# ScalarE sum-of-squares passes for the token norms: ordering successive writes of shared scratch output

A Trainium2 kernel in raw Bass, reviewed for correctness before it was run.

## The reference

~~~python
import math
import jax, jax.numpy as jnp
from jax import lax
import numpy as np
D_MODEL = 2048
BATCH = 1
SEQ = 256
DEPTH = 1
DEC_BATCH = 1
DEC_SEQ = 256
PAST_LEN = 128
HEAD_DIM = 128
NA_HEADS = 8
GQA_Q_HEADS = 8
GQA_KV_HEADS = 2
GRID_W = 64
NA_ROWS_MAX = 8
NA_COLS = 16
NA_QCOL_BLOCK = 16
NA_KCOL_BLOCK = NA_QCOL_BLOCK + NA_COLS
Q_BLOCK = 128
ROPE_THETA = 10000.0
PLE_DIM = 256
D_FF = -(-8 * D_MODEL // (3 * 256)) * 256
RMS_EPS = 1e-6
NEG_INF = -1e30
NA_WIDTH = NA_HEADS * HEAD_DIM
GQA_Q_WIDTH = GQA_Q_HEADS * HEAD_DIM
GQA_KV_WIDTH = GQA_KV_HEADS * HEAD_DIM
IN_COLS = 3 * NA_WIDTH + GQA_Q_WIDTH + 2 * GQA_KV_WIDTH + 2 * D_MODEL
kernel_name = "hybrid_natten_gqa_sandwich_encoder"
def rmsnorm(x, g):
    xf = x.astype(jnp.float32)
    y = xf * lax.rsqrt(jnp.mean(xf * xf, axis=-1, keepdims=True) + RMS_EPS)
    return (y * g.astype(jnp.float32)).astype(x.dtype)
def neighbourhood_attention(q, k, v, rpb):
    B, S, H, Dh = q.shape
    rows = S // GRID_W
    kh = min(NA_ROWS_MAX, rows)
    n_cb = GRID_W // NA_QCOL_BLOCK
    scale = 1.0 / math.sqrt(Dh)
    qc = np.arange(GRID_W).reshape(n_cb, NA_QCOL_BLOCK)
    cs = np.clip(qc - NA_COLS // 2, 0, GRID_W - NA_COLS)
    kc0 = np.clip(np.arange(n_cb) * NA_QCOL_BLOCK - NA_COLS // 2, 0, GRID_W - NA_KCOL_BLOCK)
    kc = kc0[:, None] + np.arange(NA_KCOL_BLOCK)
    col_ok = (kc[:, None, :] >= cs[..., None]) & (kc[:, None, :] < cs[..., None] + NA_COLS)
    dc_idx = np.clip(kc[:, None, :] - qc[..., None], -(NA_COLS - 1), NA_COLS - 1) + NA_COLS - 1
    col_bias = rpb.astype(jnp.float32)[:, :, dc_idx]
    col_ok = jnp.asarray(col_ok)[None, None, :, :, None, :]
    qg = q.reshape(B, rows, n_cb, NA_QCOL_BLOCK, H, Dh)
    kg = k.reshape(B, rows, GRID_W, H, Dh)[:, :, kc]
    vg = v.reshape(B, rows, GRID_W, H, Dh)[:, :, kc]
    def row_step(r):
        rs = jnp.clip(r - kh // 2, 0, rows - kh)
        q_r = lax.dynamic_index_in_dim(qg, r, axis=1, keepdims=False)
        k_r = lax.dynamic_slice_in_dim(kg, rs, kh, axis=1)
        v_r = lax.dynamic_slice_in_dim(vg, rs, kh, axis=1)
        s = jnp.einsum('bjqhd,bijkhd->bhjqik', q_r, k_r,
                       preferred_element_type=jnp.float32) * scale
        dr_idx = rs + jnp.arange(kh) - r + NA_ROWS_MAX - 1
        bias = jnp.take(col_bias, dr_idx, axis=1).transpose(0, 2, 3, 1, 4)
        s = jnp.where(col_ok, s + bias[None], NEG_INF)
        pr = jax.nn.softmax(s, axis=(-2, -1))
        return jnp.einsum('bhjqik,bijkhd->bjqhd', pr.astype(v.dtype), v_r)
    out = lax.map(row_step, jnp.arange(rows))
    return out.transpose(1, 0, 2, 3, 4, 5).reshape(B, S, H * Dh)
def axial_rope(x):
    S = x.shape[1]
    t = jnp.arange(S)
    half = x.shape[-1] // 2
    inv_freq = ROPE_THETA ** (-jnp.arange(0, half, 2, dtype=jnp.float32) / half)
    xf = x.astype(jnp.float32)
    def rot(xs, pos):
        ang = pos.astype(jnp.float32)[:, None] * inv_freq[None, :]
        cos = jnp.concatenate([jnp.cos(ang), jnp.cos(ang)], axis=-1)[None, :, None, :]
        sin = jnp.concatenate([jnp.sin(ang), jnp.sin(ang)], axis=-1)[None, :, None, :]
        x1, x2 = jnp.split(xs, 2, axis=-1)
        return xs * cos + jnp.concatenate([-x2, x1], axis=-1) * sin
    y = jnp.concatenate([rot(xf[..., :half], t // GRID_W), rot(xf[..., half:], t % GRID_W)], axis=-1)
    return y.astype(x.dtype)
def gqa_attention(q, k, v):
    B, S, Hq, Dh = q.shape
    Hkv = k.shape[2]
    G = Hq // Hkv
    nb = S // Q_BLOCK
    scale = 1.0 / math.sqrt(Dh)
    qb = q.reshape(B, nb, Q_BLOCK, Hkv, G, Dh).transpose(1, 0, 2, 3, 4, 5)
    def block(q_blk):
        s = jnp.einsum('bqhgd,bkhd->bhgqk', q_blk, k, preferred_element_type=jnp.float32) * scale
        pr = jax.nn.softmax(s, axis=-1)
        return jnp.einsum('bhgqk,bkhd->bqhgd', pr.astype(v.dtype), v)
    o = lax.map(block, qb)
    return o.transpose(1, 0, 2, 3, 4, 5).reshape(B, S, Hq * Dh)
def encoder_layer(h, p_l, g_pre_mix, w_in, rpb, g_q, g_k, w_branch_a, w_branch_b, w_out,
                  g_post_mix, g_pre_ffn, w_ffn_in, w_ffn_out, g_post_ffn, w_ple, w_ple_gate, g_ple):
    B, S, _ = h.shape
    xn = rmsnorm(h, g_pre_mix)
    proj = xn @ w_in
    offs = np.cumsum([NA_WIDTH, NA_WIDTH, NA_WIDTH, GQA_Q_WIDTH, GQA_KV_WIDTH, GQA_KV_WIDTH, D_MODEL])
    qa, ka, va, qb, kb, vb, gate_a, gate_b = jnp.split(proj, offs, axis=-1)
    qa = qa.reshape(B, S, NA_HEADS, HEAD_DIM)
    ka = ka.reshape(B, S, NA_HEADS, HEAD_DIM)
    va = va.reshape(B, S, NA_HEADS, HEAD_DIM)
    qb = axial_rope(rmsnorm(qb.reshape(B, S, GQA_Q_HEADS, HEAD_DIM), g_q))
    kb = axial_rope(rmsnorm(kb.reshape(B, S, GQA_KV_HEADS, HEAD_DIM), g_k))
    vb = vb.reshape(B, S, GQA_KV_HEADS, HEAD_DIM)
    ya = neighbourhood_attention(qa, ka, va, rpb) @ w_branch_a
    yb = gqa_attention(qb, kb, vb) @ w_branch_b
    mix = (jax.nn.sigmoid(gate_a) * ya + jax.nn.sigmoid(gate_b) * yb) @ w_out
    h = h + rmsnorm(mix, g_post_mix)
    gu = rmsnorm(h, g_pre_ffn) @ w_ffn_in
    g, u = jnp.split(gu, 2, axis=-1)
    h = h + rmsnorm((jax.nn.silu(g) * u) @ w_ffn_out, g_post_ffn)
    e = p_l @ w_ple
    h = h + rmsnorm(jax.nn.sigmoid(h @ w_ple_gate) * e, g_ple)
    return h
def setup_inputs(seed: int = 0) -> dict:
    key = jax.random.key(seed)
    ks = jax.random.split(key, 24)
    f32 = jnp.float32
    def w(k, shape, fan_in):
        return jax.random.normal(k, shape, f32) * fan_in ** -0.5
    def gain(k, shape):
        return 1.0 + 0.1 * jax.random.normal(k, shape, f32)
    return {
        "x_prompt": jax.random.normal(ks[0], (BATCH, SEQ, D_MODEL), f32),
        "x_sample": jax.random.normal(ks[1], (DEC_BATCH, DEC_SEQ, D_MODEL), f32),
        "p_prompt": jax.random.normal(ks[2], (DEPTH, BATCH, SEQ, PLE_DIM), f32),
        "p_sample": jax.random.normal(ks[3], (DEPTH, DEC_BATCH, DEC_SEQ, PLE_DIM), f32),
        "g_pre_mix": gain(ks[4], (DEPTH, D_MODEL)),
        "w_in": w(ks[5], (DEPTH, D_MODEL, IN_COLS), D_MODEL),
        "rpb": 0.1 * jax.random.normal(ks[6], (DEPTH, NA_HEADS, 2 * NA_ROWS_MAX - 1, 2 * NA_COLS - 1), f32),
        "g_q": gain(ks[7], (DEPTH, HEAD_DIM)),
        "g_k": gain(ks[8], (DEPTH, HEAD_DIM)),
        "w_branch_a": w(ks[9], (DEPTH, NA_WIDTH, D_MODEL), NA_WIDTH),
        "w_branch_b": w(ks[10], (DEPTH, GQA_Q_WIDTH, D_MODEL), GQA_Q_WIDTH),
        "w_out": w(ks[11], (DEPTH, D_MODEL, D_MODEL), D_MODEL),
        "g_post_mix": gain(ks[12], (DEPTH, D_MODEL)),
        "g_pre_ffn": gain(ks[13], (DEPTH, D_MODEL)),
        "w_ffn_in": w(ks[14], (DEPTH, D_MODEL, 2 * D_FF), D_MODEL),
        "w_ffn_out": w(ks[15], (DEPTH, D_FF, D_MODEL), D_FF),
        "g_post_ffn": gain(ks[16], (DEPTH, D_MODEL)),
        "w_ple": w(ks[17], (DEPTH, PLE_DIM, D_MODEL), PLE_DIM),
        "w_ple_gate": w(ks[18], (DEPTH, D_MODEL, D_MODEL), D_MODEL),
        "g_ple": gain(ks[19], (DEPTH, D_MODEL)),
    }
def reference(x_prompt, x_sample, p_prompt, p_sample, g_pre_mix, w_in, rpb, g_q, g_k,
              w_branch_a, w_branch_b, w_out, g_post_mix, g_pre_ffn, w_ffn_in, w_ffn_out,
              g_post_ffn, w_ple, w_ple_gate, g_ple):
    h_p = x_prompt
    h_s = x_sample
    for i in range(DEPTH):
        lw = (g_pre_mix[i], w_in[i], rpb[i], g_q[i], g_k[i], w_branch_a[i], w_branch_b[i], w_out[i],
              g_post_mix[i], g_pre_ffn[i], w_ffn_in[i], w_ffn_out[i], g_post_ffn[i],
              w_ple[i], w_ple_gate[i], g_ple[i])
        h_p = encoder_layer(h_p, p_prompt[i], *lw)
        h_s = encoder_layer(h_s, p_sample[i], *lw)
    y_prompt = h_p
    y_sample = h_s
    return (y_prompt, y_sample)
_drawn_inputs = setup_inputs
def setup_inputs(seed=0):
    import zlib
    import numpy as np
    out = dict(_drawn_inputs(seed))
    spreads = {}
    factors = {}
    for name, (base, spread) in spreads.items():
        noise = np.random.default_rng([zlib.crc32(name.encode()), seed]).standard_normal(out[name].shape)
        drawn = base * np.exp(spread * noise) if base else spread * noise
        out[name] = __import__('jax').numpy.asarray(drawn.astype(out[name].dtype))
    for name, factor in factors.items():
        out[name] = (out[name] * factor).astype(out[name].dtype)
    return out
~~~

## The kernel before

This version failed with a data race:

~~~text
RaceCondition: Single-core race (core 0)
WRITE(junk_115) without proper synchronization with prior op WRITE(junk_115) which is Activation instruction #455, but this WRITE is only synchronized with Activation instructions through #452.
Prior Instruction I-1692 : ACT Activation wait:S[block_done]>=1 out=[dt.float32@junk_115_set:[[512, 128], [1, 512]], dt.float32@ssq_126_set:[[48, 128], [1, 1]]] in=[dt.float32@bank_set+2048:[[4096, 128], [1, 512]], 0, 1, 0] func=ActivationFunctionType.Square  update:S[squared]++1
Current Instruction I-1694 : ACT Activation wait:S[block_done]>=2 out=[dt.float32@junk_115_set:[[512, 128], [1, 512]], dt.float32@ssq_126_set+4:[[48, 128], [1, 1]]] in=[dt.float32@bank_set+2560:[[4096, 128], [1, 512]], 0, 1, 0] func=ActivationFunctionType.Square  update:S[squared]++1
~~~

Parts that the change does not touch are left out, as marked.

~~~python
from contextlib import ExitStack
import numpy as np
import concourse.bass as bass
from concourse import mybir
F32 = mybir.dt.float32
F32R = mybir.dt.float32r
ALU = mybir.AluOpType
ACT = mybir.ActivationFunctionType
AX_X = mybir.AxisListType.X
P = 128
T = 512
GROUPS = 2
S = T // GROUPS
TT = T // P
D = 2048
KT = D // P
DH = 128
HEADS = 8
KV = 2
PER_KV = HEADS // KV
GRID = 64
NA_COLS = 16
NA_ROWS_MAX = 8
DF = 5632
FT = DF // P
CH = 4
CHUNKS = FT // CH
PLE = 256
EPS = 1e-6
SCALE = DH ** -0.5
NEG = -1e30
HALF = 8
PADC = 128
E_ROWS = 6
C_QA, C_KA, C_VA = 0, HEADS * DH, 2 * HEADS * DH
C_QB = 3 * HEADS * DH
C_KB = C_QB + HEADS * DH
C_VB = C_KB + KV * DH
C_GA = C_VB + KV * DH
C_GB = C_GA + D
HEAD_UNITS = 8
GROUP_UNITS = 2 + PER_KV * HEAD_UNITS
N_BRANCH = KV * GROUP_UNITS
N_OUT = N_BRANCH + KT
N_EMBED_A = N_OUT + KT
N_FFN = N_EMBED_A + 1
IN_UNITS, OUT_UNITS = 2 * CH, KT // 4
CHUNK_UNITS = IN_UNITS + OUT_UNITS
N_EMBED_B = N_FFN + CHUNKS * CHUNK_UNITS
N_PLE = N_EMBED_B + 1
NORM_FFN_IN = 1 + KV * (1 + PER_KV)
MIX, FFN, PLE_N = range(3)
G_PRE, G_POST, G_FFN, G_PFFN, G_PLE = range(5)
B_SCORE, B_PT, B_NORM, B_MISC = 2, 4, 6, 7
FB = D // T
WIDE_BANKS = (4, 0, 4, 0)
IN_BANKS = (0, 1, 2, 3, 4, 5, 6, 7)
OUT_BANKS = (0, 4, 0, 4)
TURN_A_BANKS = (4, 5, 6, 7, 2, 3)
TURN_B_BANKS = (0, 1, 2, 3)
TURN_A_AFTER = (4, 4, 4, 4, 8, 8)
TURN_B_AFTER = (12, 12, 12, 12)
BLOCK_ENDS = (*(N_OUT + 4 * f + 3 for f in range(FB)), N_EMBED_B - 1, *(N_PLE + 4 * f + 3 for f in range(FB)))
B_H_NORM = 7
LAG = 5
X_SQ_BY_ACT = 12
X_PARTS = ((0, 1), (1, 4), (4, 8), (8, 12), (12, 16))
BIAS_PARTS = HEADS * E_ROWS * GRID // T
# ... lines 69 to 92 left out
def build(nc, xT, x_tok, pT, gains, gain_rows, gains_qk, w_in, rpb, w_branch_a, w_branch_b, w_out, w_ffn_in, w_ffn_out,
          w_ple, w_ple_gate, rope_cos, rope_sin, rope_rot, flip, col_mask, ident, y):
    ctx = ExitStack()
    with ctx:
        KB = 1024
        R_X = 16512
        R_Q = R_X + 64 * KB
        R_O = R_Q + 64 * KB
        R_W = R_O + 32 * KB
        R_S = R_W + 40 * KB
# ... lines 103 to 187 left out
        bank = ctx.enter_context(nc.psum_tensor("bank", [P, 8, T], F32))
        gate_dram = nc.dram_tensor("gate_dram", [KT, 2, P, T], F32, kind="Internal")
        embed_dram = nc.dram_tensor("embed_dram", [2, P, TT, T], F32, kind="Internal")
        pad_dram = nc.dram_tensor("pad_dram", [HEADS * (2 * NA_ROWS_MAX - 1), PADC], F32, kind="Internal")
        def sem(name):
            return ctx.enter_context(nc.semaphore(name))
# ... lines 194 to 282 left out
        block_done = sem("block_done")
        squared = sem("squared")
        gained = sem("gained")
        nat_summed = sem("nat_summed")
# ... lines 287 to 291 left out
        resid_lo_ready = sem("resid_lo_ready")
        h_squared = sem("h_squared")
        embed_half = sem("embed_half")
        embed_read = sem("embed_read")
# ... lines 296 to 380 left out
                    gain_landed[i], 16)
            for kq in range(2):
                fetch_wide(N_OUT + kq, wo_v, kq, 0)
            sp.wait_ge(mix_lo_ready, KT)
            spread_gain(MIX, gain_post)
            sp.dma_start(p_f[:], p_v).then_inc(p_landed, 16)
            for i in range(2, FB * 4):
                fetch_wide(N_OUT + i, wo_v, i % 4, i // 4)
                if i in (4, 6, 8, 10):
                    t = (i - 4) // 2
                    sp.dma_start(resid[:, t], x_tok_v[:, t]).then_inc(resid_landed, 16)
            def fetch_embed(n, first):
                for half in range(2):
                    fetch(n, half, wp_v[:, :, (first + 4 * half) * P:(first + 4 * half + 4) * P], 2)
            def fetch_in(n, f):
                for i in range(CH):
                    fetch_tall(n + 2 * i, wi_v, f * P + i * P)
                    fetch_tall(n + 2 * i + 1, wi_v, f * P + (DF + i * P))
            def fetch_out(n, f, u):
                for half in range(2):
                    fetch(n + u, half, wf_v[:, bass.ds(f + 2 * half, 2), u * 4 * P:(u + 1) * 4 * P], 2)
            fetch_embed(N_EMBED_A, 0)
            fetch_in(N_FFN, 0)
            with sp.Fori(1, CHUNKS) as c:
                n = c * CHUNK_UNITS + (N_FFN - OUT_UNITS)
                for u in range(OUT_UNITS):
                    fetch_out(n, c * CH - CH, u)
                fetch_in(n + OUT_UNITS, c * CH)
            for u in range(OUT_UNITS):
                fetch_out(N_EMBED_B - OUT_UNITS, FT - CH, u)
                if u == 1:
                    sp.wait_ge(hid_lo_ready, FT)
                    spread_gain(FFN, gain_ffn)
            fetch_embed(N_EMBED_B, 8)
            for kq in range(2):
                fetch_wide(N_PLE + kq, wg_v, kq, 0)
            sp.wait_ge(unit_done, N_EMBED_B + 1)
            spread_gain(PLE_N, gain_ple)
            sp.wait_ge(embed_stored, 32)
            sp.wait_ge(h_ready, TT * FB + 2 * TT)
            for f in range(2):
                sp.dma_start(sums[:, :, f], embed_dram.ap()[f]).then_inc(embed_landed, 16)
            for i in range(2, FB * 4):
                fetch_wide(N_PLE + i, wg_v, i % 4, i // 4)
            for t in range(TT):
                for i in range(2):
                    sp.wait_ge(y_ready, TT * t + 2 * i + 2)
                    sp.dma_start(y_v[:, t, 2 * i:2 * i + 2], resid[:, t, 2 * i:2 * i + 2]).then_inc(y_stored, 16)
            sp.wait_ge(y_stored, 16 * 2 * TT)
        @block.gpsimd
        def _(pool):
            def root(q):
                pool.wait_ge(norm_var, q + 1)
                nc.gpsimd.tensor_tensor(rs[:], var[:], minus_half[:], ALU.pow).then_inc(norm_root, 1)
            nc.gpsimd.memset(rpb_pad[:], 0.0).then_inc(pad_set, 1)
            nc.gpsimd.memset(ones[:], 1.0).then_inc(ones_set, 1)
            nc.gpsimd.memset(minus_half[:], -0.5).then_inc(ones_set, 1)
            for k in range(X_SQ_BY_ACT):
                for i, (first, _) in enumerate(X_PARTS):
                    if k == first:
                        pool.wait_ge(x_landed[i], 16)
                nc.gpsimd.tensor_tensor(x_sq[:, k], x_f[:, k], x_f[:, k], ALU.mult).then_inc(x_sq_p, 1)
            pool.wait_ge(ones_set, 2)
            root(0)
            with pool.Fori(1, NORM_FFN_IN) as q:
                root(q)
            def root_t(which, t0, t1, count):
                pool.wait_ge(nat_var, count)
                nc.gpsimd.tensor_tensor(rs_t[:, which, t0:t1], var_t[:, which, t0:t1], minus_half[:, t0:t1],
                                        ALU.pow).then_inc(nat_root, 1)
            root_t(MIX, 0, TT, 1)
            pool.wait_ge(h_ready, TT * FB)
            nc.gpsimd.memset(sums[:], 0.0).then_inc(sums_zero, 1)
            root(NORM_FFN_IN)
            root_t(FFN, 0, TT, 2)
            for t in range(TT):
                root_t(PLE_N, t, t + 1, 3 + t)
        @block.scalar
        def _(act):
            def split_hi(n, par, half, free=True):
                act.wait_ge(raw_landed[half], 16 * n + 16)
                nc.scalar.copy(w_hi[:, 2 * par + half], w_raw[:, half]).then_inc(hi_ready, 1)
            def next_hi(n, par):
                act.wait_ge(unit_done, n + 1)
                for half in range(2):
                    split_hi(n + 2, par, half)
            act.dma_start(g_t[:], gains).then_inc(gains_landed, 16)
            act.dma_start(gqk_t[:], gains_qk).then_inc(gains_landed, 16)
            act.wait_ge(pad_set, 1)
            act.dma_start(rpb_pad[:, 48:48 + 2 * NA_COLS - 1], rpb).then_inc(rpb_landed, 16)
            act.wait_ge(ones_set, 2)
            nc.scalar.copy(psum_p[:, 0], minus_half[:]).then_inc(warmed, 1)
            act.wait_ge(warmed, 1)
            act.wait_ge(gains_landed, 32)
            def x_hi(k):
                for i, (first, _) in enumerate(X_PARTS):
                    if k == first:
                        act.wait_ge(x_landed[i], 16)
                nc.scalar.activation(act_hi[:, k], x_f[:, k], ACT.Identity,
                                     scale=g_t[:, G_PRE, k:k + 1]).then_inc(x_hi_ready, 1)
            split_hi(0, 0, 0)
            for k in range(KT):
                x_hi(k)
                if k == HALF - 3:
                    split_hi(0, 0, 1)
                    act.wait_ge(rpb_landed, 16)
                    act.dma_start(pad_dram.ap(), rpb_pad[:]).then_inc(pad_stored, 16)
            split_hi(1, 1, 0)
            for k in range(X_SQ_BY_ACT, KT):
                nc.scalar.activation(x_sq_last[:, k - X_SQ_BY_ACT], x_f[:, k], ACT.Square).then_inc(x_sq_s, 1)
            split_hi(1, 1, 1)
            act.wait_ge(pad_stored, 16)
            rows = 2 * NA_ROWS_MAX - 1
            for h in range(HEADS):
                for rl in range(2):
                    first = (h * rows + NA_ROWS_MAX - 1 - 2 - rl) * PADC
                    act.dma_start(bias_flipped[rl * GRID:(rl + 1) * GRID, h],
                                  bass.AP(pad_dram, first, [[1, GRID], [PADC, E_ROWS], [1, GRID]])).then_inc(
                                      table_landed, 16)
            act.wait_ge(const_landed, 48)
            nc.scalar.copy(rot_t[:], rot_f[:]).then_inc(rot_ready, 1)
            def head_norm_inputs(n, g):
                act.wait_ge(unit_read, n + 2)
                nc.scalar.activation(qk_sq[:], qk_raw[:], ACT.Square).then_inc(qk_sq_ready, 1)
                nc.scalar.activation(qk_hi[:], qk_raw[:], ACT.Identity,
                                     scale=gqk_t[:, g:g + 1]).then_inc(qk_hi_ready, 1)
            def rope_high(e, dst):
                act.wait_ge(rope_done, e + 1)
                nc.scalar.copy(dst[:], rope_c[:]).then_inc(rope_hi_ready, 1)
            def na_high(n, dst):
                act.wait_ge(unit_read, n + 2)
                nc.scalar.copy(dst[:], qkv_f[:]).then_inc(na_hi_ready, 1)
            def exps(ready, value, src, which, scale, done):
                act.wait_ge(ready, value)
                for t in range(TT):
                    ins = nc.scalar.activation(probs[:, t], src[:, t], ACT.Exp, bias=neg_top[:, which, t:t + 1],
                                               scale=scale, accum_out=psum_p[:, which, t:t + 1])
                    ins.then_inc(done, 1)
            def evacuate_pT(ready, value, done):
                act.wait_ge(ready, value)
                for g in range(GROUPS):
                    nc.scalar.copy(probs_T_hi[:, g].rearrange("p a b -> p (a b)"), bank[:, B_PT + g]).then_inc(done, 1)
            def store_gate(n, slot, m, which):
                act.wait_ge(unit_read, n + 2)
                act.dma_start(gate_dram.ap()[bass.ds(m, 1), which].rearrange("m p t -> p (m t)"),
                              gate_out[:, slot]).then_inc(gate_stored[slot], 16)
            scores = bank[:, B_SCORE:B_SCORE + 2].rearrange("p g (q s) -> p (g q) s", q=2)
            def head(j, r, last):
                n0 = j * GROUP_UNITS
                n = r * HEAD_UNITS + (n0 + 2)
                hd = r + j * PER_KV
                next_hi(n, 0)
                head_norm_inputs(n, 0)
                next_hi(n + 1, 1)
                na_high(n + 1, ka_hi)
                rope_high(r + (j * (PER_KV + 1) + 1), q_hi)
                next_hi(n + 2, 0)
                na_high(n + 2, qa_hi)
                exps(neg_top_b, hd + 1, scores, 0, SCALE, exp_b)
                next_hi(n + 3, 1)
                evacuate_pT(turned_b, hd + 1, pT_hi_b)
                exps(neg_top_a, hd + 1, na_scores, 1, 1.0, exp_a)
                next_hi(n + 4, 0)
                store_gate(n + 4, 0, r * 2 + 2 * j * PER_KV, 0)
                act.wait_ge(va_turned, hd + 1)
                nc.scalar.copy(va_tok_hi[:].rearrange("p a b -> p (a b)"), bank[:, B_NORM]).then_inc(va_hi_ready, 1)
                next_hi(n + 5, 1)
                store_gate(n + 5, 1, r * 2 + (2 * j * PER_KV + 1), 0)
                evacuate_pT(turned_a, hd + 1, pT_hi_a)
                next_hi(n + 6, 0)
                store_gate(n + 6, 0, r * 2 + 2 * j * PER_KV, 1)
                if last:
                    act.wait_ge(head_a_read, HEADS)
                    for k in range(KT):
                        nc.scalar.copy(head_hi[:, k], head_f[:, k]).then_inc(head_hi_ready, 1)
                act.wait_ge(unit_done, n + 8)
                store_gate(n + 7, 1, r * 2 + (2 * j * PER_KV + 1), 1)
                next_hi(n + 7, 1)
            for j in range(KV):
                n0 = j * GROUP_UNITS
                next_hi(n0, 0)
                head_norm_inputs(n0, 1)
                next_hi(n0 + 1, 1)
                rope_high(j * (PER_KV + 1), k_hi)
                act.wait_ge(vb_turned, j + 1)
                nc.scalar.copy(vb_tok_hi[:].rearrange("p a b -> p (a b)"), bank[:, B_PT]).then_inc(vb_hi_ready, 1)
                rolled = PER_KV - (j == KV - 1)
                with act.Fori(0, rolled) as r:
                    head(j, r, False)
            head(KV - 1, PER_KV - 1, True)
            with act.Fori(0, KT // 2) as i:
                for slot in range(2):
                    n = i * 2 + (N_BRANCH + slot)
                    act.wait_ge(gate_landed[slot], i * 16 + 16)
                    nc.scalar.activation(gate_in[:, slot], gate_in[:, slot], ACT.Sigmoid).then_inc(gates_open, 1)
                    next_hi(n, slot)
                    act.wait_ge(mixed, i * 2 + (slot + 1))
                    nc.scalar.copy(act_hi[:, bass.ds(i * 2 + slot, 1)], mix_a[:].rearrange(
                        "p (a t) -> p a t", a=1)).then_inc(mix_hi_ready, 1)
            def square_sum(src, which, t, fb):
                nc.scalar.activation(junk[:], src, ACT.Square,
                                     accum_out=ssq[:, which, t, fb:fb + 1]).then_inc(squared, 1)
            def square_banks(fb):
                for t in range(TT):
                    wait_block(act, fb, t)
                    square_sum(bank[:, WIDE_BANKS[fb] + t], MIX, t, fb)
            for fb in range(FB):
                for kq in range(4):
                    n = N_OUT + 4 * fb + kq
                    if kq == 3 and fb == FB - 1:
                        act.wait_ge(p_landed, 16)
                        nc.scalar.copy(p_hi[:], p_f[:]).then_inc(p_hi_ready, 1)
                        square_banks(fb)
                        next_hi(n, n % 2)
                    else:
                        next_hi(n, n % 2)
                        if kq == 3:
                            square_banks(fb)
            def embed_part(which, part, banks):
                if part:
                    act.wait_ge(unit_done, (N_EMBED_A, N_EMBED_B)[which] + 1)
                else:
                    act.wait_ge(embed_half, which + 1)
                for t in range(TT):
                    nc.scalar.copy(embed[:, part, t], bank[:, banks + t]).then_inc(embed_read, 1)
            def high(which, k, banks):
                act.wait_ge(turned_h, which * KT + k + 1)
                src = bank[:, banks[k % len(banks)]]
                if which == 0:
                    nc.scalar.activation(act_hi[:, k], src, ACT.Identity,
                                         scale=g_t[:, G_FFN, k:k + 1]).then_inc(resid_hi_ready, 1)
                else:
                    nc.scalar.copy(act_hi[:, k], src).then_inc(resid_hi_ready, 1)
            def square_h(t):
                act.wait_ge(h_ready, TT * FB)
                nc.scalar.activation(sums[:, 0].rearrange("p f c -> p (f c)"),
                                     resid[:, t].rearrange("p f c -> p (f c)"), ACT.Square,
                                     accum_out=ssq_h[:, t:t + 1]).then_inc(h_squared, 1)
            act.wait_ge(gained, TT * FB)
            embed_part(0, 0, 4)
            for k in range(KT):
                high(0, k, TURN_A_BANKS)
                if k == 1:
                    act.wait_ge(unit_done, N_EMBED_A + 1)
                    split_hi(N_EMBED_A + 2, N_EMBED_A % 2, 0)
                    embed_part(0, 1, 0)
                if k == 4:
                    split_hi(N_EMBED_A + 2, N_EMBED_A % 2, 1)
                if k in (10, 13):
                    square_h(k // 13)
            act.wait_ge(embed_read, 2 * TT)
            for f in range(2):
                act.dma_start(embed_dram.ap()[f], embed[:, f]).then_inc(embed_stored, 16)
            def ffn_in(n, f, first=False):
                for i in range(CH):
                    par = (N_FFN + 2 * i) % 2
                    next_hi(n + 2 * i, par)
                    ahead = first and i == 0
                    if ahead:
                        act.wait_ge(unit_done, n + 2)
                        split_hi(n + 3, 1 - par, 0)
                        split_hi(n + 3, 1 - par, 1)
                    if ahead:
                        square_h(2)
                        square_h(3)
                    act.wait_ge(ffn_read, n + (2 * i + 1 - N_FFN))
                    nc.scalar.activation(tmp[:, 0], tmp[:, 0], ACT.Silu).then_inc(silu_ready, 1)
                    if not ahead:
                        act.wait_ge(unit_done, n + 2 * i + 2)
                        split_hi(n + 2 * i + 3, 1 - par, 0)
                    if ahead:
                        act.wait_ge(embed_stored, 32)
                    act.wait_ge(hid_ready, f + i + 1)
                    nc.scalar.copy(hid_hi[:, i], sq[:, 0]).then_inc(hid_hi_ready, 1)
                    if not ahead:
                        split_hi(n + 2 * i + 3, 1 - par, 1)
            def ffn_out(n):
                for u in range(OUT_UNITS):
                    next_hi(n + u, (N_FFN + u) % 2)
            ffn_in(N_FFN, 0, True)
            with act.Fori(1, CHUNKS) as c:
                n = c * CHUNK_UNITS + (N_FFN - OUT_UNITS)
                ffn_out(n)
                ffn_in(n + OUT_UNITS, c * CH)
            for u in range(OUT_UNITS):
                n = N_EMBED_B - OUT_UNITS + u
                if u < OUT_UNITS - 1:
                    next_hi(n, n % 2)
                for t in range(TT):
                    if u < OUT_UNITS - 1:
                        act.wait_ge(ffn_read, n + 1 - N_FFN)
                    else:
                        act.wait_ge(summed, t + 1)
                    square_sum(sums[:, t, u], FFN, t, u)
                if u == OUT_UNITS - 1:
                    next_hi(n, n % 2)
            embed_part(1, 0, 0)
            for k in range(KT):
                high(1, k, TURN_B_BANKS)
                if k == 1:
                    act.wait_ge(unit_done, N_EMBED_B + 1)
                    split_hi(N_PLE + 1, (N_PLE + 1) % 2, 0)
                    embed_part(1, 1, 4)
                if k == 2:
                    split_hi(N_PLE + 1, (N_PLE + 1) % 2, 1)
                if k in (7, 11, 15):
                    next_hi(N_PLE + k // 4 - 1, (N_PLE + k // 4 - 1) % 2)
            def sigmoid(fb, t):
                wait_block(act, FB + 1 + fb, t)
                if TT * fb + t >= 2:
                    act.wait_ge(gated_ready, TT * fb + t - 1)
                nc.scalar.activation(sig[:, t % 2], bank[:, WIDE_BANKS[fb] + t], ACT.Sigmoid).then_inc(sig_ready, 1)
            def square_gated(fb, t):
                act.wait_ge(gated_ready, TT * fb + t + 1)
                square_sum(gated[:, t % 2], PLE_N, t, fb)
            act.wait_ge(gained, 2 * TT * FB)
            for fb in range(FB):
                for kq in range(4):
                    n = N_PLE + 4 * fb + kq
                    if N_PLE + 3 <= n < N_PLE + 4 * FB - 2:
                        next_hi(n, n % 2)
                sigmoid(fb, 0)
                for t in range(1, TT):
                    sigmoid(fb, t)
                    square_gated(fb, t - 1)
                square_gated(fb, TT - 1)
        @block.vector
        def _(dve):
            def split_lo(n, par, half):
                dve.wait_ge(hi_ready, 2 * n + half + 1)
                nc.vector.tensor_tensor(w_lo[:, 2 * par + half], w_raw[:, half],
                                        w_hi[:, 2 * par + half].bitcast(F32), ALU.subtract).then_inc(lo_ready, 1)
            def next_lo(n, par):
                for half in range(2):
                    split_lo(n + 2, par, half)
            def mean_square(q, width, src_bank):
                dve.wait_ge(norm_summed, q + 1)
                nc.vector.tensor_scalar(var[:], bank[:, src_bank, 0:TT], 1.0 / width, EPS, ALU.mult,
                                        ALU.add).then_inc(norm_var, 1)
            def diagonal(q, first=False):
                dve.wait_ge(norm_root, q + 1)
                if not first:
                    dve.wait_ge(norm_spread, q)
                nc.vector.tensor_tensor(diag[:], ident_t[:].unsqueeze(1).to_broadcast([P, TT, P]),
                                        rs[:].unsqueeze(2).to_broadcast([P, TT, P]), ALU.mult).then_inc(norm_diag, 1)
            def evacuate(n, par, dst):
                dve.wait_ge(unit_done, n + 1)
                nc.vector.tensor_tensor(dst, bank[:, par], rstd[:], ALU.mult).then_inc(unit_read, 1)
            nc.vector.memset(top[:], 0.0).then_inc(lo_ready, 1)
            nc.vector.memset(neg_top[:], 0.0).then_inc(lo_ready, 1)
            nc.vector.memset(inv_p[:], 0.0).then_inc(unit_read, 1)
            dve.wait_ge(gains_landed, 32)
            def x_lo(k):
                dve.wait_ge(x_hi_ready, k + 1)
                nc.vector.scalar_tensor_tensor(act_lo[:, k], x_f[:, k], g_t[:, G_PRE, k:k + 1],
                                               act_hi[:, k].bitcast(F32), ALU.mult, ALU.subtract).then_inc(x_lo_ready, 1)
            split_lo(0, 0, 0)
            for k in range(KT):
                x_lo(k)
                if k == HALF - 2:
                    split_lo(0, 0, 1)
            split_lo(1, 1, 0)
            split_lo(1, 1, 1)
            dve.wait_ge(x_sq_p, 8)
            nc.vector.tensor_tensor(x_sq[:, 0:4], x_sq[:, 0:4], x_sq[:, 4:8], ALU.add).then_inc(x_sq_added, 1)
            dve.wait_ge(x_sq_p, 12)
            dve.wait_ge(x_sq_added, 1)
            nc.vector.tensor_tensor(x_sq[:, 0:4], x_sq[:, 0:4], x_sq[:, 8:12], ALU.add).then_inc(x_sq_added, 1)
            dve.wait_ge(x_sq_s, 4)
            dve.wait_ge(x_sq_added, 2)
            nc.vector.tensor_tensor(x_sq[:, 0:4], x_sq[:, 0:4], x_sq_last[:], ALU.add).then_inc(x_sq_added, 1)
            dve.wait_ge(x_sq_added, 3)
            nc.vector.tensor_tensor(x_sq[:, 0:2], x_sq[:, 0:2], x_sq[:, 2:4], ALU.add).then_inc(x_sq_added, 1)
            dve.wait_ge(x_sq_added, 4)
            nc.vector.tensor_tensor(sq_sum[:], x_sq[:, 0], x_sq[:, 1], ALU.add).then_inc(x_sq_added, 1)
            split_lo(2, 0, 0)
            def bias_parts(first, end):
                dve.wait_ge(mask_landed, 32)
                for i in range(first, end):
                    dve.wait_ge(flipped, i + 1)
                    nc.vector.tensor_tensor(
                        bias[:].rearrange("p h e c -> p (h e) c")[:, 8 * i:8 * i + 8],
                        bank[:, B_SCORE + i % 4].rearrange("p (a c) -> p a c", c=GRID),
                        mask_t[:].unsqueeze(1).to_broadcast([P, 8, GRID]), ALU.add).then_inc(bias_read, 1)
            mean_square(0, D, B_NORM)
            split_lo(2, 0, 1)
            dve.wait_ge(ident_landed, 16)
            diagonal(0, True)
            bias_parts(0, 1)
            dve.wait_ge(norm_spread, 1)
            nc.vector.tensor_copy(rstd[:], bank[:, B_NORM]).then_inc(rstd_ready, 1)
            dve.wait_ge(rstd_ready, 1)
            def low_part(e, g):
                dve.wait_ge(qk_hi_ready, e + 1)
                nc.vector.scalar_tensor_tensor(qk_lo[:], qk_raw[:], gqk_t[:, g:g + 1], qk_hi[:].bitcast(F32),
                                               ALU.mult, ALU.subtract).then_inc(qk_lo_ready, 1)
            def na_low(value, hi, lo):
                dve.wait_ge(na_hi_ready, value)
                nc.vector.tensor_tensor(lo[:], qkv_f[:], hi[:].bitcast(F32), ALU.subtract).then_inc(na_lo_ready, 1)
            def rope(e, q, g, hi, lo):
                mean_square(q, DH, B_NORM)
                dve.wait_ge(qk_rotated, e + 1)
                nc.vector.tensor_tensor(rope_s[:], bank[:, B_MISC], sin_t[:], ALU.mult).then_inc(rope_s_ready, 1)
                diagonal(q)
                nc.vector.scalar_tensor_tensor(rope_c[:], qk_raw[:], gqk_t[:, g:g + 1], cos_t[:],
                                               ALU.mult, ALU.mult).then_inc(rope_c_ready, 1)
                dve.wait_ge(rope_c_ready, e + 1)
                nc.vector.tensor_tensor(rope_c[:], rope_c[:], rope_s[:], ALU.add).then_inc(rope_added, 1)
                dve.wait_ge(rope_added, e + 1)
                dve.wait_ge(norm_spread, q + 1)
                nc.vector.tensor_tensor(rope_c[:], rope_c[:], bank[:, B_NORM], ALU.mult).then_inc(rope_done, 1)
                dve.wait_ge(rope_hi_ready, e + 1)
                nc.vector.tensor_tensor(lo[:], rope_c[:], hi[:].bitcast(F32), ALU.subtract).then_inc(rope_lo_ready, 1)
            def low_of_bank(hi_sem, value, lo, hi, b, done):
                dve.wait_ge(hi_sem, value)
                nc.vector.tensor_tensor(lo.rearrange("p a b -> p (a b)"), bank[:, b],
                                        hi.bitcast(F32).rearrange("p a b -> p (a b)"), ALU.subtract).then_inc(done, 1)
            def low_pT(hi_sem, hd, done):
                for g in range(GROUPS):
                    low_of_bank(hi_sem, hd * 2 + (g + 1), probs_T_lo[:, g], probs_T_hi[:, g], B_PT + g, done)
            def normalise(exp_sem, value, which, inv_sem, done):
                dve.wait_ge(exp_sem, value * TT)
                nc.vector.reciprocal(inv_p[:, which], psum_p[:, which]).then_inc(inv_sem, 1)
                dve.wait_ge(inv_sem, value)
                for t in range(TT):
                    nc.vector.tensor_scalar(probs[:, t], probs[:, t], inv_p[:, which, t:t + 1], None,
                                            ALU.mult).then_inc(done, 1)
            def head_low(k):
                dve.wait_ge(head_hi_ready, k + 1)
                nc.vector.tensor_tensor(head_lo[:, k], head_f[:, k], head_hi[:, k].bitcast(F32),
                                        ALU.subtract).then_inc(head_lo_ready, 1)
            scores = bank[:, B_SCORE:B_SCORE + 2].rearrange("p g (q s) -> p (g q) s", q=2)
            def head(j, r, last):
                n0 = j * GROUP_UNITS
                e0 = j * (PER_KV + 1)
                n = r * HEAD_UNITS + (n0 + 2)
# ... lines 817 to 932 left out
            def token_var(which, t0, t1, squares, count):
                dve.wait_ge(squared, squares)
                nc.vector.tensor_reduce(ssq_t[:, which, t0:t1], ssq[:, which, t0:t1], AX_X, ALU.add).then_inc(nat_summed, 1)
                dve.wait_ge(nat_summed, count)
# ... lines 937 to 971 left out
            next_lo(N_FFN + 1, (N_FFN + 1) % 2)
            dve.wait_ge(h_squared, TT)
            nc.vector.tensor_scalar(var[:], ssq_h[:], 1.0 / D, EPS, ALU.mult, ALU.add).then_inc(norm_var, 1)
            diagonal(NORM_FFN_IN)
# ... lines 976 to 1012 left out
            for u in range(OUT_UNITS):
                n = N_EMBED_B - OUT_UNITS + u
                if u < OUT_UNITS - 1:
# ... lines 1016 to 1021 left out
                    for t in range(TT):
                        dve.wait_ge(squared, TT * FB + TT * u + t + 1)
                        gain(sums[:, t, u], FFN, t, u, gain_ffn)
                else:
                    for t in range(TT):
                        wait_block(dve, FB, t)
                        add_block(u, t).then_inc(summed, 1)
                        if t:
                            dve.wait_ge(squared, TT * FB + TT * u + t)
                            gain(sums[:, t - 1, u], FFN, t - 1, u, gain_ffn)
                    dve.wait_ge(squared, 2 * TT * FB)
                    gain(sums[:, TT - 1, u], FFN, TT - 1, u, gain_ffn)
            next_lo(N_EMBED_B - 1, (N_EMBED_B - 1) % 2)
# ... lines 1035 to 1039 left out
            def gate_block(fb, t):
                i = TT * fb + t
                dve.wait_ge(sig_ready, i + 1)
                if i >= 2:
                    dve.wait_ge(squared, 2 * TT * FB + i - 1)
                    dve.wait_ge(gained, 2 * TT * FB + i - 1)
                e = sums[:, t, fb] if fb < 2 else embed[:, fb - 2, t]
# ... lines 1047 to 1069 left out
        def _(pe):
# ... lines 1071 to 1256 left out
            for fb in range(FB):
                if fb == 1:
                    pe.wait_ge(unit_read, N_OUT + 1)
                if fb > 1:
                    pe.wait_ge(gained, TT * (fb - 1))
                    pe.wait_ge(squared, TT * (fb - 1))
                for kq in range(4):
                    wide_unit(N_OUT + 4 * fb + kq, WIDE_BANKS[fb], kq,
# ... lines 1265 to 1284 left out
            def banks_read(count):
                pe.wait_ge(gained, count)
                pe.wait_ge(squared, count)
            pe.wait_ge(p_lo_ready, 1)
            embed_unit(N_EMBED_A, ((4, lambda: banks_read(3 * TT)), (0, lambda: banks_read(4 * TT))))
# ... lines 1290 to 1370 left out
def kernel(x_prompt, x_sample, p_prompt, p_sample, g_pre_mix, w_in, rpb, g_q, g_k, w_branch_a, w_branch_b,
# ... lines 1372 to 1397 left out
    aps = {name: nc.dram_tensor(name, a.shape, mybir.dt.from_np(a.dtype), kind="ExternalInput").ap()
           for name, a in feeds.items()}
    aps["y"] = nc.dram_tensor("y", (T, D), F32, kind="ExternalOutput").ap()
# ... lines 1401 to 1404 left out
~~~

## The change

The three sandwich norms and the pre-FFN norm take their sums of squares on ScalarE with `ACT.Square` and `accum_out`, and the elementwise result goes to scratch that nobody reads. The change makes each pass wait for the previous pass to finish before it writes the same scratch again. `square_sum` waits on `squared` at its own running index, and `square_h` waits on `h_squared` at `t`. Both semaphores already exist, so no new one is needed.

~~~diff
--- before.py
+++ after.py
@@ -577,8 +577,10 @@
                     act.wait_ge(mixed, i * 2 + (slot + 1))
                     nc.scalar.copy(act_hi[:, bass.ds(i * 2 + slot, 1)], mix_a[:].rearrange(
                         "p (a t) -> p a t", a=1)).then_inc(mix_hi_ready, 1)
             def square_sum(src, which, t, fb):
+                if which or fb or t:
+                    act.wait_ge(squared, (which * FB + fb) * TT + t)
                 nc.scalar.activation(junk[:], src, ACT.Square,
                                      accum_out=ssq[:, which, t, fb:fb + 1]).then_inc(squared, 1)
             def square_banks(fb):
                 for t in range(TT):
@@ -612,8 +614,10 @@
                 else:
                     nc.scalar.copy(act_hi[:, k], src).then_inc(resid_hi_ready, 1)
             def square_h(t):
                 act.wait_ge(h_ready, TT * FB)
+                if t:
+                    act.wait_ge(h_squared, t)
                 nc.scalar.activation(sums[:, 0].rearrange("p f c -> p (f c)"),
                                      resid[:, t].rearrange("p f c -> p (f c)"), ACT.Square,
                                      accum_out=ssq_h[:, t:t + 1]).then_inc(h_squared, 1)
             act.wait_ge(gained, TT * FB)
~~~

## The check

The check is the build for the chip, then a run in the instruction-level simulator with its race detector on. The run must end, and the outputs must be finite and agree with the reference within bounds. The ways it can end:

A. it passes
B. a data race: two accesses to the same memory (SBUF, PSUM or DRAM) that nothing orders, a PSUM bank conflict among them
C. a semaphore race: a wait that different increments can meet, or an increment or clear that is not ordered with a wait and can change what the wait sees
D. deadlock or hang: instructions wait on each other for ever, whether the build finds the cycle, the simulator stops, or the run times out
E. NaN or inf turns up in an output or on the way
F. wrong values: finite, but they differ from the reference by more than the check allows
G. a read of memory that was never written or still holds another tile's data, or an access out of bounds
H. the build refuses the kernel: no space, an operand or instruction that the hardware rules do not allow, or a check of the builder such as low-precision accumulation
I. the chip stops the program with an error

## The review, before the run

**Reported race, `junk`.** `FB = 4` and `TT = 4`, so the new wait value is `(which * 4 + fb) * 4 + t`.
- MIX runs `fb` then `t` and waits for 1..15; the first call is exempt.
- FFN runs `u` then `t` and waits for 16..31.
- PLE runs `square_gated` in the order t = 0, 1, 2, 3 inside each `fb` and waits for 32..47.

In each case the value equals the number of earlier `square_sum` calls, and every call adds one. The wait is therefore exact and cannot block on a later instruction. In the shown code only `square_sum` increments `squared`. This closes the reported write-after-write.

**`ssq`.** Each call writes its own element `[which, t, fb]`. `token_var` waits on `squared` before reducing. Safe.

**PSUM banks in the output projection.** For `fb` > 1, PE waits for `gained` and `squared` at `TT * (fb - 1)`. That gives 4 before banks 4–7 are rewritten and 8 before banks 0–3. `embed_unit` waits for 12 and then 16. Safe.

**`sig` and `gated`.** `sigmoid` waits for `gated_ready` at i-1. `gate_block` waits for `squared` at 32+i-1, which is the square of block i-2. Two slots suffice.

**Order in the first FFN chunk.** ACT issues `split_hi(n + 3, ...)` before `square_h(2)` and `square_h(3)`. DVE needs those high parts for `next_lo(N_FFN + 1, ...)`, after which it waits for `h_squared` at `TT`. No cycle is visible there.

**`square_h` among its own calls.** All four calls write `sums[:, 0]`. The new `act.wait_ge(h_squared, t)` orders call t after call t-1. Safe between ACT and ACT.

**`sums[:, 0]` against Pool: least trust.** `sums` has a second writer at the same point. After `root_t(MIX, 0, TT, 1)`, Pool runs:

`pool.wait_ge(h_ready, TT * FB)`
`nc.gpsimd.memset(sums[:], 0.0).then_inc(sums_zero, 1)`

`square_h` begins with `act.wait_ge(h_ready, TT * FB)` and then writes `sums[:, 0]`. Both engines are released by the same value, 16, and both write token tile 0 of `sums`.

What could order them? ACT's stream from `act.wait_ge(gained, TT * FB)` to `square_h(0)` at k = 10 is fully shown. It waits on `gained`, `embed_half`, `turned_h`, `unit_done`, `raw_landed` and `h_ready`, and never on `sums_zero`. In the other direction, the memset precedes `root(NORM_FFN_IN)`, so Pool has not yet met anything derived from `h_squared`.

An indirect order would need PE or DVE to wait on `sums_zero` before the tenth or so turn of `h`. Those lines are hidden, but turning `resid` has no use for a cleared accumulator. The natural consumer is DVE before its first FFN accumulation, which comes later. The Trainium skill's big-picture page says engines are independent and synchronise only through semaphores, so elapsed time proves nothing.

The values look wrong as well. The FFN accumulation in a rolled loop appears to need `sums` at zero. If the memset lands first, squares of `resid` remain in tile 0. If it lands last, the result is right only by luck. The scratch pass should finish before the clear, for example with Pool waiting for `h_squared` at `TT`, or it should use another buffer.

The previous run stopped in the MIX squares, before this code, so its report says nothing about this pair. With `junk` fixed, execution reaches `square_h(0)`, and the detector should report two unsynchronised writes of `sums`.

**Numerics and build.** The change adds only waits, with no new operand or shape.

Chances: A 7%, B 82%, C 1%, D 3%, E 1%, F 4%, G 1%, H 1%, I 0%.

Forecast: B

## The result

The version failed with a data race.

~~~text
PsumBankConflict: PSUM bank conflict (core 0): DVE READ(bank) and the earlier Activation READ(bank) both use PSUM bank 4, partitions 0-31, and nothing orders them: the earlier instruction is Activation instruction #455 and engine DVE is only synchronized with Activation instructions through #454. Two engines may not access one 2048-byte PSUM bank within the same 32-partition quadrant at the same time, reads included and whether or not their bytes overlap (here partitions 0-127 on Activation and 0-127 on DVE): the bank is one single-ported RAM per partition and the hardware does not arbitrate. On trn2 the NEFF runs to completion and NRT reports TRAINIUM_NC_ERROR_TYPE_PSUM_COLLISION (NRT_EXEC_COMPLETED_WITH_ERR, code 1004), a colliding read can return corrupted data and a colliding Activation or DVE write is mostly dropped; measured for every pairing of a PE write, an Activation read or write and a DVE read or write in one block, clean across quadrants and across banks. Order the two with a semaphore wait, or put them on different banks. (neuron-cc's scheduler fences such pairs, in a pass concourse does not run; Tile serializes the accesses to each PSUM bank.)
Prior Instruction I-1692 : ACT Activation wait:S[block_done]>=1 out=[dt.float32@junk_115_set:[[512, 128], [1, 512]], dt.float32@ssq_126_set:[[48, 128], [1, 1]]] in=[dt.float32@bank_set+2048:[[4096, 128], [1, 512]], 0, 1, 0] func=ActivationFunctionType.Square  update:S[squared]++1
Current Instruction I-3243 : DVE TensorTensor wait:S[block_done]>=1 out=[dt.float32@sums_98_set:[[8192, 128], [1, 512]]] in=[dt.float32@bank_set+2048:[[4096, 128], [1, 512]], dt.float32@gain_post_97_set:[[2048, 128], [1, 512]]] op=AluOpType.mult  update:S[gained]++1
~~~

## The repair

A later version passed the same check. Against the failing version:

~~~diff
--- before.py
+++ after.py
@@ -443,21 +443,22 @@
             pool.wait_ge(ones_set, 2)
             root(0)
             with pool.Fori(1, NORM_FFN_IN) as q:
                 root(q)
             def root_t(which, t0, t1, count):
                 pool.wait_ge(nat_var, count)
                 nc.gpsimd.tensor_tensor(rs_t[:, which, t0:t1], var_t[:, which, t0:t1], minus_half[:, t0:t1],
                                         ALU.pow).then_inc(nat_root, 1)
             root_t(MIX, 0, TT, 1)
+            root(NORM_FFN_IN)
             pool.wait_ge(h_ready, TT * FB)
+            pool.wait_ge(h_squared, TT)
             nc.gpsimd.memset(sums[:], 0.0).then_inc(sums_zero, 1)
-            root(NORM_FFN_IN)
             root_t(FFN, 0, TT, 2)
             for t in range(TT):
                 root_t(PLE_N, t, t + 1, 3 + t)
         @block.scalar
         def _(act):
             def split_hi(n, par, half, free=True):
                 act.wait_ge(raw_landed[half], 16 * n + 16)
                 nc.scalar.copy(w_hi[:, 2 * par + half], w_raw[:, half]).then_inc(hi_ready, 1)
             def next_hi(n, par):
@@ -578,19 +579,19 @@
                     nc.scalar.copy(act_hi[:, bass.ds(i * 2 + slot, 1)], mix_a[:].rearrange(
                         "p (a t) -> p a t", a=1)).then_inc(mix_hi_ready, 1)
             def square_sum(src, which, t, fb):
                 if which or fb or t:
                     act.wait_ge(squared, (which * FB + fb) * TT + t)
                 nc.scalar.activation(junk[:], src, ACT.Square,
                                      accum_out=ssq[:, which, t, fb:fb + 1]).then_inc(squared, 1)
             def square_banks(fb):
                 for t in range(TT):
-                    wait_block(act, fb, t)
+                    act.wait_ge(gained, TT * fb + t + 1)
                     square_sum(bank[:, WIDE_BANKS[fb] + t], MIX, t, fb)
             for fb in range(FB):
                 for kq in range(4):
                     n = N_OUT + 4 * fb + kq
                     if kq == 3 and fb == FB - 1:
                         act.wait_ge(p_landed, 16)
                         nc.scalar.copy(p_hi[:], p_f[:]).then_inc(p_hi_ready, 1)
                         square_banks(fb)
                         next_hi(n, n % 2)
@@ -1256,19 +1257,18 @@
                         for i in range(4):
                             k = 4 * kq + i
                             last = wide_matmuls(base + t, tokens(act_hi, k, t), tokens(act_lo, k, t), 2 * par + i // 2,
                                                 i % 2, False, k == KT - 1)
                         end_block(last, t)
             for fb in range(FB):
                 if fb == 1:
                     pe.wait_ge(unit_read, N_OUT + 1)
                 if fb > 1:
-                    pe.wait_ge(gained, TT * (fb - 1))
                     pe.wait_ge(squared, TT * (fb - 1))
                 for kq in range(4):
                     wide_unit(N_OUT + 4 * fb + kq, WIDE_BANKS[fb], kq,
                               gate=(lambda k: pe.wait_ge(mix_lo_ready, k + 1)) if fb == 0 else None)
             def embed_unit(n, halves):
                 for half, (base, free) in enumerate(halves):
                     pe.wait_ge(lo_ready, 2 * n + half + 3)
                     free()
                     for k in range(2):
@@ -1281,19 +1281,18 @@
                 if k >= len(banks):
                     pe.wait_ge(resid_lo_ready, which * KT + k - len(banks) + 1)
                 else:
                     pe.wait_ge(embed_read, embedded[k])
                 for t in range(TT):
                     last = nc.tensor.transpose(bank[:, banks[k % len(banks)], t * P:(t + 1) * P],
                                                resid[:, t, k // 4, (k % 4) * P:(k % 4 + 1) * P], ident_t[:])
                 last.then_inc(turned_h, 1)
             def banks_read(count):
-                pe.wait_ge(gained, count)
                 pe.wait_ge(squared, count)
             pe.wait_ge(p_lo_ready, 1)
             embed_unit(N_EMBED_A, ((4, lambda: banks_read(3 * TT)), (0, lambda: banks_read(4 * TT))))
             def pair(n, banks):
                 ahead = len(TURN_A_BANKS) - 1
                 for k in range(ahead):
                     turn(0, k, TURN_A_BANKS, TURN_A_AFTER)
                 for k in range(KT + LAG):
                     if k + ahead < KT:
~~~

## Which parts matter

Each of these was run through the same check:

- the repair without its part at lines 1265 to 1265 (from `pe.wait_ge(gained, TT * (fb - 1))`) of the failing version: passed the check
- the repair without its part at lines 1290 to 1290 (from `pe.wait_ge(gained, count)`) of the failing version: passed the check
- only the part of the repair at lines 587 to 587 (from `wait_block(act, fb, t)`) of the failing version: failed with a data race ("RaceCondition: Single-core race (core 0) / WRITE(sums_98) without proper synchronization with prior op WRITE(sums_98) which is Activation instruction #517, but this WRITE is only synchronized with Activation instructions through #513. / Prior Instruction I-1839 : ACT Activation wait:S[h_ready]>=16 out=[dt.float32@sums_98_set:[[8192, 128], [1, 2048]], dt.float32@ssq_h_130_set:[[4, 128], [1, 1]]] in=[dt.float32@resid_93_set:[[8192, 128], [1, 2048]], 0, 1, 0] func=ActivationFunctionType.Square  update:S[h_squared]++1")
- the repair without its part at lines 452 to 454 (from `pool.wait_ge(h_ready, TT * FB)`) of the failing version: failed with a data race ("RaceCondition: Single-core race (core 0) / WRITE(sums_98) without proper synchronization with prior op WRITE(sums_98) which is Activation instruction #517, but this WRITE is only synchronized with Activation instructions through #513. / Prior Instruction I-1839 : ACT Activation wait:S[h_ready]>=16 out=[dt.float32@sums_98_set:[[8192, 128], [1, 2048]], dt.float32@ssq_h_130_set:[[4, 128], [1, 1]]] in=[dt.float32@resid_93_set:[[8192, 128], [1, 2048]], 0, 1, 0] func=ActivationFunctionType.Square  update:S[h_squared]++1")
- only the part of the repair at lines 452 to 454 (from `pool.wait_ge(h_ready, TT * FB)`) of the failing version: failed with a data race, as before
- only the part of the repair at lines 1265 to 1265 (from `pe.wait_ge(gained, TT * (fb - 1))`) of the failing version: failed with a data race, as before

## Why

The first failure is a PSUM bank conflict between ScalarE and VectorE in the mix norm.

In `square_banks`, ScalarE gates the block with `wait_block(act, fb, t)` and has no wait on VectorE there. It then reads `bank[:, WIDE_BANKS[fb] + t]`. For `fb = 0`, `t = 0` that is bank 4. The message agrees: I-1692 reads `bank_set+2048`, which is 2048 / 512 = bank 4, and its accumulator output is element 0 of `ssq`.

VectorE reads the same bank. I-3243 multiplies `bank_set+2048` by `gain_post` into `sums` and increments `gained`. Both instructions carry `wait:S[block_done]>=1`, a count that says nothing of the other reader.

Nothing orders the two engines. The message says VectorE is synchronised with ScalarE only through #454, and the square is #455. Both are reads, but the checker counts two engines in one bank and quadrant as a conflict, reads included.

The diff under review adds waits only among ScalarE's own squares, and the first square is exempt. It closed the reported `junk` race: the run with line 587 alone goes on past the mix squares to `square_h(0)`. It touched neither side of this one. The conflicting reads are in unchanged code, so the fault was most likely there already, behind the `junk` report.

The repair replaces `wait_block(act, fb, t)` by `act.wait_ge(gained, TT * fb + t + 1)`. ScalarE now squares a block only after VectorE has finished reading it. VectorE may go on to the next block, which lies in another bank. Since the VectorE instruction itself waits on `block_done`, the order after PE is kept. This is a real cure: it separates the two accesses in time.

With that part alone, the run fails on `sums`. The prior write is I-1839, a square with `wait:S[h_ready]>=16` that writes `sums` and element 0 of `ssq_h`, which is `square_h(0)`. The later writer is not printed. Leaving out only the Pool part gives the same message, so that part cures it, and the reordered `nc.gpsimd.memset(sums[:], 0.0)` is the evident other writer. In the failing version Pool and ScalarE were both released by `h_ready` at `TT * FB`.

The repair puts the memset after `pool.wait_ge(h_squared, TT)`, so all four squares are done first. It also moves `root(NORM_FFN_IN)` ahead of the memset. That root waits for a `norm_var` increment which VectorE issues after `dve.wait_ge(h_squared, TT)`, so the move by itself appears to give the same order. Move alone and wait alone were not run.

Both parts are needed. The Pool part alone still fails with a data race, as does the part at line 1265 alone.

The deletions of `pe.wait_ge(gained, ...)` on PE are unrelated to the fault. After the repair a square follows its gain, so `squared` implies `gained`. The repair passed without either deletion taken singly; omitting both at once was not run.

The evidence does not settle what values the failing version would have produced, nor whether the `sums` race would have spoiled them.

## On a chip

Yes, if the two reads overlap, and nothing orders them; how likely the overlap is on the chip was not measured. The Trainium skill's page "PSUM — Partial Sum Buffer" reports that ScalarE reads against VectorE reads on one bank and quadrant raised `PSUM_COLLISION` on trn2 in every measured execute with overlapping streams, and that colliding readers mostly got wrong data. This kernel was not run on a chip.

## The review in hindsight

The letter was right, but the pair named was not the one that stopped the run. The step that went wrong is "PSUM banks in the output projection", closed with "`embed_unit` waits for 12 and then 16. Safe." It checked only that PE does not rewrite a bank before its readers finish, and did not ask whether the two readers are ordered against each other.

The printed PE lines wait for both `gained` and `squared` before reusing the banks, which hints at two reading engines. ScalarE's side shows `wait_block(act, fb, t)` and no wait on `gained` before its square. The FFN path, by contrast, has `dve.wait_ge(squared, TT * FB + TT * u + t + 1)` before its gain. VectorE's mix lines are left out, so the missing order could be suspected there but not proved.

"With `junk` fixed, execution reaches `square_h(0)`" was therefore wrong. The `sums` finding itself was sound: with only line 587 repaired, the run fails on `sums` with `square_h(0)` as the prior write, and the repair makes Pool wait for `h_squared` at `TT`, as the review proposed.

## What to carry to other kernels

When two engines consume the same PSUM block, order the readers against each other as well as against the matmul that writes and rewrites the bank. Reads by two engines in one bank and quadrant at the same time collide on trn2. When a change closes one reported race, list every other pair released by the same semaphore value, because a detector that stops at the first race can hide several: here a `junk` race, a bank conflict and a `sums` race came out one after another. If one reader is made to wait for the other, the writer's wait on the later reader may already cover the earlier one; check the counts before dropping the other wait.
